# A change to a kernel

A Trainium2 kernel in Tile. Each change is traced through the code before it is run; then its result is given, and at the end why.

## The inputs

From the reference program:

~~~python
D_MODEL = 1024
BATCH = 1
SEQ = 256
DEPTH = 2
HEAD_DIM = 64
N_HEADS_DIFF = 8
N_HEADS_MOBA = 8
DIFF_HALF = HEAD_DIM // 2
MOBA_BLOCK = 256
MOBA_TOPK = 3
MOBA_Q_CHUNK = 64
ATTN_Q_BLOCK = 128
GMLP_CHUNK = 128
GMLP_GROUPS = 8
GMLP_WIDTH = 512
CONV_CH = 512
CONV_KERNEL = 31
D_FF = -(-8 * D_MODEL // (3 * 256)) * 256
ROPE_THETA = 10000.0
EPS = 1e-6
N_EVEN = (DEPTH + 1) // 2
N_ODD = DEPTH // 2
EVEN_IN = 3 * N_HEADS_DIFF * HEAD_DIM + 3 * N_HEADS_MOBA * HEAD_DIM
EVEN_OUT = (N_HEADS_DIFF + N_HEADS_MOBA) * HEAD_DIM
ODD_IN = 2 * GMLP_WIDTH + 2 * CONV_CH
ODD_OUT = GMLP_WIDTH + CONV_CH
kernel_name = "hybrid_diffattn_moba_gmlp_conformer_block"
_first_inputs = setup_inputs
_narrow_inputs = setup_inputs
~~~

The reference program's inputs, by name, type and shape:

~~~text
x: float32 [1, 256, 1024]
attn_norm_g: float32 [2, 1024]
ffn_norm_g: float32 [2, 1024]
ffn_w_in: float32 [2, 1024, 5632]
ffn_w_out: float32 [2, 2816, 1024]
even_w_in: float32 [1, 1024, 3072]
even_w_out: float32 [1, 1024, 1024]
diff_q_norm_g: float32 [1, 32]
diff_k_norm_g: float32 [1, 32]
diff_lambda_q1: float32 [1, 32]
diff_lambda_k1: float32 [1, 32]
diff_lambda_q2: float32 [1, 32]
diff_lambda_k2: float32 [1, 32]
diff_subln_g: float32 [1, 64]
moba_q_norm_g: float32 [1, 64]
moba_k_norm_g: float32 [1, 64]
odd_w_in: float32 [1, 1024, 2048]
odd_b_in: float32 [1, 2048]
odd_w_out: float32 [1, 1024, 1024]
gmlp_ln_g: float32 [1, 512]
gmlp_ln_b: float32 [1, 512]
gmlp_w_s: float32 [1, 8, 128, 128]
gmlp_b_s: float32 [1, 8, 128]
conv_w: float32 [1, 31, 512]
conv_b: float32 [1, 512]
conv_ln_g: float32 [1, 512]
conv_ln_b: float32 [1, 512]
~~~

## The kernel

This version passes the check below.

~~~python
import math
from contextlib import ExitStack
import numpy as np
import concourse.bass as bass
import concourse.tile as tile
from concourse import mybir
from concourse.masks import make_identity
from concourse._compat import with_exitstack
F32 = mybir.dt.float32
FR = mybir.dt.float32r
AF = mybir.ActivationFunctionType
ALU = mybir.AluOpType
AX = mybir.AxisListType
P = 128
S = 256
D = 1024
KT = D // P
MT = S // P
FF = 2816
FT = FF // P
NH = 8
EPS = 1e-6
NEG = -3.0e38
TAPS = 31
LAMBDA_INIT = 0.8 - 0.6 * math.exp(-0.3 * 0)
class Weights:
    def __init__(self, halves, per, axis):
        self.halves, self.per, self.axis = halves, per, axis
    def at(self, i, cols=None):
        if self.axis == "k":
            return tuple(h[:, i % self.per, :] for h in self.halves[i // self.per])
        return tuple(h[:, i, :] for h in self.halves[cols])
@with_exitstack
def trunk_kernel(ctx: ExitStack, tc: tile.TileContext, a: dict, out: bass.AP):
    nc = tc.nc
    consts = ctx.enter_context(tc.tile_pool(name="consts", bufs=1))
    wraw = ctx.enter_context(tc.tile_pool(name="wraw", bufs=3))
    wsplit = ctx.enter_context(tc.tile_pool(name="wsplit", bufs=9))
    act = ctx.enter_context(tc.tile_pool(name="act", bufs=1))
    small = ctx.enter_context(tc.tile_pool(name="small", bufs=4))
    pmm = ctx.enter_context(tc.tile_pool(name="pmm", bufs=4, space=bass.MemoryType.PSUM))
    def mm_bank():
        return pmm.tile([P, 512], F32, name="mm")
    def scratch():
        return act.tile([P, 512], F32, name="scr", tag="scr", bufs=6)
    xs = act.tile([P, MT, D], F32, name="xs")
    def load_x(m):
        nc.sync.dma_start(xs[:, m, :], a["x"][0, m * P:(m + 1) * P, :])
    load_x(0)
    def load_w(src, shape, axis, pieces=1, lo_engine=None):
        rows_, cols = shape
        n = rows_ * cols
        raw = wraw.tile([P, 2048], F32, name="raw")
        rv = raw[:, :n].rearrange("p (a b) -> p a b", a=rows_)
        step = rows_ // pieces
        for i in range(pieces):
            nc.sync.dma_start(rv[:, i * step:(i + 1) * step, :], src[:, i * step:(i + 1) * step, :])
        halves = []
        for f in range(2):
            hi = wsplit.tile([P, 1024], FR, name="whi")
            lo = wsplit.tile([P, 1024], FR, name="wlo")
            if axis == "k":
                part, hr = rv[:, f * rows_ // 2:(f + 1) * rows_ // 2, :], rows_ // 2
            else:
                part, hr = rv[:, :, f * cols // 2:(f + 1) * cols // 2], rows_
            hv = hi[:, :n // 2].rearrange("p (a b) -> p a b", a=hr)
            lv = lo[:, :n // 2].rearrange("p (a b) -> p a b", a=hr)
            nc.scalar.activation(hv, part, AF.Copy)
            (lo_engine or nc.vector).tensor_tensor(lv, part, hv.bitcast(F32), op=ALU.subtract)
            halves.append((hv, lv))
        return Weights(halves, rows_ // 2, axis)
    def passes(ps, lhs, rhs, first, last):
        nc.tensor.matmul(ps, lhs[0], rhs[0], start=first, stop=False)
        nc.tensor.matmul(ps, lhs[0], rhs[1], start=False, stop=False)
        nc.tensor.matmul(ps, lhs[1], rhs[0], start=False, stop=last)
    def split(hi, lo, src):
        nc.scalar.activation(hi, src, AF.Copy)
        nc.vector.tensor_tensor(lo, src, hi.bitcast(F32), op=ALU.subtract)
    ident = consts.tile([P, P], F32, name="ident")
    make_identity(nc, ident)
    vec_src = (
        ("attn_g", a["attn_norm_g"][0].rearrange("(k p) -> k p", p=P)),
        ("b_in", a["odd_b_in"][0].rearrange("(k p) -> k p", p=P)),
        ("conv_b", a["conv_b"][0].rearrange("(k p) -> k p", p=P)),
        ("cln_g", a["conv_ln_g"][0].rearrange("(k p) -> k p", p=P)),
        ("cln_b", a["conv_ln_b"][0].rearrange("(k p) -> k p", p=P)),
        ("ln_g", a["gmlp_ln_g"][0].rearrange("(k p) -> k p", p=P)),
        ("ln_b", a["gmlp_ln_b"][0].rearrange("(k p) -> k p", p=P)),
    )
    rows = {}
    at = 0
    for name, src in vec_src:
        rows[name] = at
        at += src.shape[0]
    nvec = at
    assert nvec <= 64
    vec_rows = act.tile([64, P], F32, name="vec_rows")
    vec = consts.tile([P, 64], F32, name="vec")
    def load_vecs(names, queue):
        for name, src in vec_src:
            if name in names:
                queue.dma_start(vec_rows[rows[name]:rows[name] + src.shape[0], :], src)
    def col(name, i):
        return vec[:, rows[name] + i:rows[name] + i + 1]
    def bcast(ap, parts=P):
        return bass.AP(tensor=ap.tensor, offset=ap.offset, ap=[[0, parts]] + [list(x) for x in ap.ap])
    neg_half = consts.tile([P, 16], F32, name="neg_half")
    nc.gpsimd.memset(neg_half, -0.5)
    mask = consts.tile([P, S], F32, name="mask")
    nc.gpsimd.memset(mask, 0.0)
    nc.gpsimd.affine_select(out=mask[:, P:], in_=mask[:, P:], compare_op=ALU.is_ge, fill=NEG, base=0,
                            pattern=[[-1, P]], channel_multiplier=1)
    load_vecs(("attn_g",), nc.scalar)
    def rsqrt_mean(dst, ss, n, width):
        t = small.tile([P, width], F32, name="ms", tag=f"ms{width}")
        nc.vector.tensor_scalar(t, ss, 1.0 / n, EPS, op0=ALU.mult, op1=ALU.add)
        nc.gpsimd.tensor_tensor(dst, t, neg_half[:, :width], op=ALU.pow)
    def row_factor(m):
        ss = small.tile([P, 2], F32, name="ss")
        for n in range(2):
            nc.scalar.activation(scratch(), xs[:, m, n * 512:(n + 1) * 512], AF.Square, accum_out=ss[:, n:n + 1])
        t = small.tile([P, 2], F32, name="st2")
        nc.vector.tensor_scalar(t[:, 0:1], ss[:, 0:1], ss[:, 1:2], 1.0 / D, op0=ALU.add, op1=ALU.mult)
        nc.vector.tensor_scalar(t[:, 1:2], t[:, 0:1], EPS, None, op0=ALU.add)
        r = small.tile([P, 1], F32, name="rm")
        nc.gpsimd.tensor_tensor(r, t[:, 1:2], neg_half[:, :1], op=ALU.pow)
        return r
    def new_xT():
        return (act.tile([P, KT, S], FR, name="xT_hi", tag="xT_hi"), act.tile([P, KT, S], FR, name="xT_lo", tag="xT_lo"))
    def gain_rows(src):
        g = act.tile([P, D], F32, name="gB", tag="gB", bufs=1)
        nc.scalar.dma_start(g, bcast(src))
        return g
    def normed_T(m, xT, gB, ptag):
        r = row_factor(m)
        ms = slice(m * P, (m + 1) * P)
        for n in range(2):
            xn = scratch()
            nc.vector.scalar_tensor_tensor(xn, xs[:, m, n * 512:(n + 1) * 512], r, gB[:, n * 512:(n + 1) * 512],
                                           op0=ALU.mult, op1=ALU.mult)
            pt = ptag()
            for j in range(4):
                nc.tensor.transpose(pt[:, j * P:(j + 1) * P], xn[:, j * P:(j + 1) * P], ident)
            split(xT[0][:, 4 * n:4 * n + 4, ms], xT[1][:, 4 * n:4 * n + 4, ms], pt.rearrange("p (a b) -> p a b", b=P))
    def rows_w(src, k0, kn):
        return src[k0 * P:(k0 + kn) * P, :].rearrange("(k p) n -> p k n", p=P)
    def out_step(lhs, w, k, i, m, n, ps, first, last):
        ms = slice(m * P, (m + 1) * P)
        wt = w.at(i)
        passes(ps, (lhs[0][:, k, ms], lhs[1][:, k, ms]),
               (wt[0][:, n * 512:(n + 1) * 512], wt[1][:, n * 512:(n + 1) * 512]), first, last)
    def residual(m, pss):
        for n in range(2):
            ns = slice(n * 512, (n + 1) * 512)
            nc.vector.tensor_tensor(xs[:, m, ns], pss[m][n], xs[:, m, ns], op=ALU.add)
    def acc4():
        return [[mm_bank() for _ in range(2)] for _ in range(MT)]
    def out_tail(src, lhs, k0, nk, pss, finish, first=False):
        ws = [load_w(rows_w(src, k, 2), (2, D), "k") for k in range(k0, k0 + nk, 2)]
        for m in range(MT):
            for n in range(2):
                for k in range(k0, k0 + nk):
                    out_step(lhs, ws[(k - k0) // 2], k, (k - k0) % 2, m, n, pss[m][n], first and k == k0, k == k0 + nk - 1)
            finish(m)
    def ffn(layer, xT, fp, ptag, next_finish):
        w_in = a["ffn_w_in"][layer]
        hT = (fp.tile([P, FT, S], FR, name="hT_hi"), fp.tile([P, FT, S], FR, name="hT_lo"))
        def load_in(c0, axis):
            return load_w(w_in[:, c0:c0 + 256].rearrange("(k p) n -> p k n", p=P), (KT, 256), axis)
        wg, wu = load_in(0, "k"), load_in(FF, "k")
        for m in range(MT):
            ms = slice(m * P, (m + 1) * P)
            ps = mm_bank()
            for i, w in enumerate((wg, wu)):
                for k in range(KT):
                    passes(ps[:, i * 256:(i + 1) * 256], (xT[0][:, k, ms], xT[1][:, k, ms]), w.at(k), k == 0, k == KT - 1)
            sg = scratch()
            nc.scalar.activation(sg[:, :256], ps[:, :256], AF.Silu)
            nc.vector.tensor_tensor(sg[:, 256:], ps[:, 256:], sg[:, :256], op=ALU.mult)
            pt = ptag()
            for f in range(2):
                nc.tensor.transpose(pt[:, f * P:(f + 1) * P], sg[:, 256 + f * P:256 + (f + 1) * P], ident)
            split(hT[0][:, 0:2, ms], hT[1][:, 0:2, ms], pt[:, :256].rearrange("p (a b) -> p a b", b=P))
        for j in range(1, FT // 2):
            banks = []
            for part in range(2):
                w = load_in(part * FF + j * 256, "c")
                ps = mm_bank()
                for f in range(2):
                    for k in range(KT):
                        passes(ps[:, f * S:(f + 1) * S], w.at(k, f), (xT[0][:, k, :], xT[1][:, k, :]), k == 0, k == KT - 1)
                banks.append(ps)
            sg = scratch()
            nc.scalar.activation(sg, banks[0], AF.Silu)
            h = scratch()
            nc.vector.tensor_tensor(h, banks[1], sg, op=ALU.mult)
            split(hT[0][:, 2 * j:2 * j + 2, :].rearrange("p a b -> p (a b)"),
                  hT[1][:, 2 * j:2 * j + 2, :].rearrange("p a b -> p (a b)"), h)
        pss = acc4()
        w_out = a["ffn_w_out"][layer]
        for k0 in range(0, FT - 4, 2):
            w = load_w(rows_w(w_out, k0, 2), (2, D), "k")
            for m in range(MT):
                for i in range(2):
                    for n in range(2):
                        out_step(hT, w, k0 + i, i, m, n, pss[m][n], k0 + i == 0, False)
        out_tail(w_out, hT, FT - 4, 4, pss, lambda m: (residual(m, pss), next_finish(m)))
    xT = new_xT()
    rx = []
    with tc.tile_pool(name="attn", bufs=1) as ap, tc.tile_pool(name="pat", bufs=1, space=bass.MemoryType.PSUM) as pat:
        def tq():
            return pat.tile([P, 512], F32, name="tq", tag="tq", bufs=3)
        pt = tq()
        nc.tensor.transpose(pt[:, :8], vec_rows[:8, :], ident[:8, :8])
        nc.vector.tensor_copy(vec[:, :8], pt[:, :8])
        w_in = a["even_w_in"][0]
        def load_in(c0, k0, pieces=1):
            return load_w(w_in[k0 * P:(k0 + 4) * P, c0:c0 + 512].rearrange("(k p) n -> p k n", p=P), (4, 512), "k", pieces)
        w_dk = [load_in(512, 0, 2)]
        load_x(1)
        w_dk.append(load_in(512, 4))
        for m in range(MT):
            ms = slice(m * P, (m + 1) * P)
            for n in range(2):
                pt = tq()
                for j in range(4):
                    nc.tensor.transpose(pt[:, j * P:(j + 1) * P], xs[:, m, (4 * n + j) * P:(4 * n + j + 1) * P], ident)
                for j in range(4):
                    k = 4 * n + j
                    g = col("attn_g", k)
                    nc.scalar.activation(xT[0][:, k, ms], pt[:, j * P:(j + 1) * P], AF.Copy, scale=g)
                    nc.vector.scalar_tensor_tensor(xT[1][:, k, ms], pt[:, j * P:(j + 1) * P], g, xT[0][:, k, ms].bitcast(F32),
                                                   op0=ALU.mult, op1=ALU.subtract)
            rx.append(row_factor(m))
        rope = consts.tile([P, MT, 192], F32, name="rope")
        nc.gpsimd.dma_start(rope, a["rope"].rearrange("(m p) c -> p m c", p=P))
        gC, gS = {}, {}
        for name, src, n, c0 in (("dk", "diff_k_norm_g", 32, 0), ("dq", "diff_q_norm_g", 32, 0),
                                 ("mk", "moba_k_norm_g", 64, 64), ("mq", "moba_q_norm_g", 64, 64)):
            h = n // 2
            g = ap.tile([P, n], F32, name=f"g_{name}")
            nc.gpsimd.dma_start(g, bcast(a[src][0]))
            gC[name] = ap.tile([P, MT, n], F32, name=f"gC_{name}")
            gS[name] = ap.tile([P, MT, n], F32, name=f"gS_{name}")
            for m in range(MT):
                nc.gpsimd.tensor_tensor(gC[name][:, m, :], g, rope[:, m, c0:c0 + n], op=ALU.mult)
                nc.gpsimd.tensor_tensor(gS[name][:, m, :h], g[:, h:], rope[:, m, c0 + n:c0 + n + h], op=ALU.mult)
                nc.gpsimd.tensor_tensor(gS[name][:, m, h:], g[:, :h], rope[:, m, c0 + n + h:c0 + 2 * n], op=ALU.mult)
        lvec = ap.tile([P, 4, 32], F32, name="lvec")
        for i, name in enumerate(("diff_lambda_q1", "diff_lambda_k1", "diff_lambda_q2", "diff_lambda_k2")):
            nc.gpsimd.dma_start(lvec[:, i, :], bcast(a[name][0]))
        sub_rows = ap.tile([1, 2, 64], F32, name="sub_rows")
        nc.gpsimd.dma_start(sub_rows[:, 0, :], a["diff_subln_g"])
        nc.gpsimd.dma_start(sub_rows[:, 1, :], a["diff_subln_g"])
        cT = (ap.tile([P, KT, S], FR, name="cT_hi"), ap.tile([P, KT, S], FR, name="cT_lo"))
        def project(ws, m):
            ps = mm_bank()
            ms = slice(m * P, (m + 1) * P)
            for k in range(KT):
                passes(ps, (xT[0][:, k, ms], xT[1][:, k, ms]), ws[k // 4].at(k % 4), k == 0, k == KT - 1)
            return ps
        T, scales = {}, {}
        def qk_prep(name, ps, m, n, want_scaled):
            nh = 512 // n
            h = n // 2
            if name not in T:
                T[name] = ap.tile([P, 4, S], F32, name=f"T_{name}")
                scales[name] = []
            dT = T[name]
            sq = scratch()
            nc.scalar.activation(sq, ps, AF.Square, scale=rx[m])
            t1 = scratch()
            t2 = scratch()
            psv = ps.rearrange("p (a b) -> p a b", b=n)
            t1v = t1.rearrange("p (a b) -> p a b", b=n)
            t2v = t2.rearrange("p (a b) -> p a b", b=n)
            c = gC[name][:, m, None, :].to_broadcast([P, nh, n])
            s = gS[name][:, m, None, :].to_broadcast([P, nh, n])
            ss = small.tile([P, 16], F32, name="ssh")
            nc.vector.tensor_reduce(ss[:, :nh], sq.rearrange("p (a b) -> p a b", b=n), axis=AX.X, op=ALU.add)
            ms_ = small.tile([P, 16], F32, name="msh")
            nc.vector.tensor_scalar(ms_[:, :nh], ss[:, :nh], 1.0 / n, EPS, op0=ALU.mult, op1=ALU.add)
            rs = ap.tile([P, 16], F32, name="rsh", tag="rsh", bufs=4)
            nc.gpsimd.tensor_tensor(rs[:, :nh], ms_[:, :nh], neg_half[:, :nh], op=ALU.pow)
            nc.vector.scalar_tensor_tensor(t1v, psv, rx[m], c, op0=ALU.mult, op1=ALU.mult)
            nc.vector.scalar_tensor_tensor(t2v[:, :, :h], psv[:, :, h:], rx[m], s[:, :, :h], op0=ALU.mult, op1=ALU.mult)
            nc.vector.scalar_tensor_tensor(t2v[:, :, h:], psv[:, :, :h], rx[m], s[:, :, h:], op0=ALU.mult, op1=ALU.mult)
            nc.vector.tensor_tensor(t1, t1, t2, op=ALU.add)
            if want_scaled:
                nc.vector.tensor_tensor(t1v, t1v, rs[:, :nh, None].to_broadcast([P, nh, n]), op=ALU.mult)
            else:
                sc = ap.tile([P, 16], F32, name="sc_neg", tag="sc_neg", bufs=4)
                nc.vector.tensor_scalar(sc[:, :nh], rs[:, :nh], -(n ** -0.5), None, op0=ALU.mult)
                scales[name].append(sc)
            pt = tq()
            for j in range(4):
                nc.tensor.transpose(pt[:, j * P:(j + 1) * P], t1[:, j * P:(j + 1) * P], ident)
            nc.scalar.activation(dT[:, :, m * P:(m + 1) * P], pt.rearrange("p (a b) -> p a b", b=P), AF.Copy)
        V = {"dv": [], "mv": []}
        def v_prep(name, ps, m):
            v = ap.tile([P, 512], F32, name=name, tag=name, bufs=2)
            nc.scalar.activation(v, ps, AF.Copy, scale=rx[m])
            V[name].append(v)
        def scores(qT, kT, rows_, j, m, sc, ps, e, nmax, sums):
            kn = (m + 1) * P
            nc.tensor.matmul(ps, qT[rows_, j, m * P:(m + 1) * P], kT[rows_, j, :kn], start=True, stop=True)
            sm = ap.tile([P, S], F32, name="sm", tag="sm", bufs=2)
            nc.vector.tensor_tensor_reduce(sm[:, :kn], ps, mask[:, S - kn:], sc, 3.0e38, ALU.add, ALU.min, nmax)
            nc.scalar.activation(e, sm[:, :kn], AF.Exp, bias=nmax, scale=-1.0, accum_out=sums)
        def pv(w, m, v, h, po):
            kb = m + 1
            pt = tq()
            for b in range(kb):
                nc.tensor.transpose(pt[:, b * P:(b + 1) * P], w[:, b * P:(b + 1) * P], ident)
            wT = ap.tile([P, S], F32, name="wT", tag="wT", bufs=3)
            nc.scalar.activation(wT[:, :kb * P], pt[:, :kb * P], AF.Copy)
            for b in range(kb):
                nc.tensor.matmul(po, wT[:, b * P:(b + 1) * P], v[b][:, h * 64:(h + 1) * 64], start=b == 0, stop=b == kb - 1)
        def heads_T(o, m, j0, scale):
            pt = tq()
            for j in range(4):
                nc.tensor.transpose(pt[:, j * P:(j + 1) * P], o[:, j * P:(j + 1) * P], ident)
            ms = slice(m * P, (m + 1) * P)
            ptv = pt.rearrange("p (a b) -> p a b", b=P)
            hi, lo = cT[0][:, j0:j0 + 4, ms], cT[1][:, j0:j0 + 4, ms]
            if scale is None:
                split(hi, lo, ptv)
            else:
                nc.scalar.activation(hi, ptv, AF.Copy, scale=scale)
                nc.vector.scalar_tensor_tensor(lo, ptv, scale, hi.bitcast(F32), op0=ALU.mult, op1=ALU.subtract)
        def diff_head(m, h, po, r, neg_lam):
            kn = (m + 1) * P
            ps = tq()
            sums = small.tile([P, 2], F32, name="dsum")
            nmax = small.tile([P, 2], F32, name="dmax")
            es = []
            for i in range(2):
                e = ap.tile([P, S], F32, name="e", tag="e", bufs=5)
                r0 = (h % 2) * 64 + i * 32
                scores(T["dq"], T["dk"], slice(r0, r0 + 32), h // 2, m, scales["dq"][m][:, 2 * h + i:2 * h + i + 1],
                       ps[:, i * kn:(i + 1) * kn], e[:, :kn], nmax[:, i:i + 1], sums[:, i:i + 1])
                es.append(e)
            nc.vector.reciprocal(r[:, h, :], sums)
            c = small.tile([P, 1], F32, name="dc")
            nc.vector.scalar_tensor_tensor(c, sums[:, 0:1], neg_lam, r[:, h, 1:2], op0=ALU.mult, op1=ALU.mult)
            nc.vector.scalar_tensor_tensor(es[0][:, :kn], es[1][:, :kn], c, es[0][:, :kn], op0=ALU.mult, op1=ALU.add)
            pv(es[0], m, V["dv"], h, po[:, h * 64:(h + 1) * 64])
        def diff_out(m, po, r, sub_g):
            o = scratch()
            ov = o.rearrange("p (a b) -> p a b", b=64)
            nc.vector.tensor_tensor(ov, po.rearrange("p (a b) -> p a b", b=64), r[:, :, 0:1].to_broadcast([P, NH, 64]),
                                    op=ALU.mult)
            sq = scratch()
            nc.scalar.activation(sq, o, AF.Square)
            ss = small.tile([P, NH], F32, name="oss")
            nc.vector.tensor_reduce(ss, sq.rearrange("p (a b) -> p a b", b=64), axis=AX.X, op=ALU.add)
            rs = small.tile([P, NH], F32, name="ors")
            rsqrt_mean(rs, ss, 64, NH)
            nc.vector.tensor_tensor(ov, ov, rs[:, :, None].to_broadcast([P, NH, 64]), op=ALU.mult)
            heads_T(o, m, 0, sub_g)
        def moba_head(m, h, po, sums, nmax):
            kn = (m + 1) * P
            ps = tq()
            e = ap.tile([P, S], F32, name="e", tag="e", bufs=5)
            r0 = (h % 2) * 64
            scores(T["mq"], T["mk"], slice(r0, r0 + 64), h // 2, m, scales["mq"][m][:, h:h + 1], ps[:, :kn], e[:, :kn],
                   nmax[:, h:h + 1], sums[:, h:h + 1])
            pv(e, m, V["mv"], h, po[:, h * 64:(h + 1) * 64])
        def moba_out(m, po, sums):
            r = small.tile([P, NH], F32, name="mr")
            nc.vector.reciprocal(r, sums)
            o = scratch()
            nc.vector.tensor_tensor(o.rearrange("p (a b) -> p a b", b=64), po.rearrange("p (a b) -> p a b", b=64),
                                    r[:, :, None].to_broadcast([P, NH, 64]), op=ALU.mult)
            heads_T(o, m, 4, None)
        def qk_steps(name, c0, n, want_scaled, ws=None):
            for m in range(MT):
                if m == 0 and ws is None:
                    ws = [load_in(c0, 0), load_in(c0, 4)]
                qk_prep(name, project(ws, m), m, n, want_scaled)
                yield
        def v_steps(name, c0):
            for m in range(MT):
                if m == 0:
                    ws = [load_in(c0, 0), load_in(c0, 4)]
                v_prep(name, project(ws, m), m)
                yield
        for _ in qk_steps("dk", 512, 32, True, w_dk):
            pass
        for _ in qk_steps("dq", 0, 32, False):
            pass
        lsum = ap.tile([P, 4], F32, name="lsum")
        ljunk = ap.tile([P, 32], F32, name="ljunk")
        for i in range(2):
            nc.vector.tensor_tensor_reduce(ljunk, lvec[:, 2 * i, :], lvec[:, 2 * i + 1, :], 1.0, 0.0,
                                           ALU.mult, ALU.add, lsum[:, i:i + 1])
        lexp = ap.tile([P, 2], F32, name="lexp")
        nc.scalar.activation(lexp, lsum[:, 0:2], AF.Exp)
        neg_lam = ap.tile([P, 1], F32, name="neg_lam")
        nc.vector.tensor_tensor(lsum[:, 2:3], lexp[:, 1:2], lexp[:, 0:1], op=ALU.subtract)
        nc.vector.tensor_scalar(neg_lam, lsum[:, 2:3], -LAMBDA_INIT, None, op0=ALU.add)
        sub_g = ap.tile([P, 1], F32, name="sub_g")
        pt = tq()
        nc.tensor.transpose(pt[:, :1], sub_rows.rearrange("o a b -> o (a b)"), ident[:1, :1])
        nc.vector.tensor_scalar(sub_g, pt[:, :1], 1.0 - LAMBDA_INIT, None, op0=ALU.mult)
        for _ in v_steps("dv", 1024):
            pass
        def chain(*gens):
            for g in gens:
                yield from g
        filler = chain(qk_steps("mk", 2048, 64, True), qk_steps("mq", 1536, 64, False), v_steps("mv", 2560))
        step = 0
        for m in range(MT):
            po = pat.tile([P, 512], F32, name="po", tag="po")
            r = ap.tile([P, NH, 2], F32, name="dr", tag="dr", bufs=2)
            for h in range(NH):
                diff_head(m, h, po, r, neg_lam)
                step += 1
                if step % 5 in (1, 3):
                    next(filler, None)
            diff_out(m, po, r, sub_g)
        for _ in filler:
            pass
        gB = gain_rows(a["ffn_norm_g"][0])
        w_out = a["even_w_out"][0]
        pss = acc4()
        def out_steps():
            for k0 in range(0, 4, 2):
                w = load_w(rows_w(w_out, k0, 2), (2, D), "k")
                for i in range(2):
                    for m in range(MT):
                        for n in range(2):
                            out_step(cT, w, k0 + i, i, m, n, pss[m][n], k0 + i == 0, False)
                        yield
        filler = out_steps()
        for m in range(MT):
            po = pat.tile([P, 512], F32, name="po", tag="po")
            sums = ap.tile([P, NH], F32, name="msum", tag="msum", bufs=2)
            nmax = ap.tile([P, NH], F32, name="mmax", tag="mmax", bufs=2)
            for h in range(NH):
                moba_head(m, h, po, sums, nmax)
                if h % 2:
                    next(filler, None)
            moba_out(m, po, sums)
        xT = new_xT()
        def finish(m):
            residual(m, pss)
            normed_T(m, xT, gB, tq)
        out_tail(w_out, cT, 4, 4, pss, finish)
    wsT = consts.tile([P, NH, P], F32, name="wsT")
    biasT = consts.tile([P, 4, P], F32, name="biasT")
    cw = consts.tile([P, TAPS, 4], F32, name="cw")
    bv = consts.tile([P, 512], F32, name="bv")
    ones = consts.tile([P, P], F32, name="ones")
    mean_w = consts.tile([P, P], F32, name="mean_w")
    def odd_setup(ptag):
        load_vecs([n for n, _ in vec_src if n != "attn_g"], nc.gpsimd)
        pt = ptag()
        nc.tensor.transpose(pt[:, :nvec], vec_rows[:nvec, :], ident[:nvec, :nvec])
        nc.vector.tensor_copy(vec[:, 8:nvec], pt[:, 8:nvec])
        nc.gpsimd.dma_start(bv, bcast(a["odd_b_in"][0, 512:1024]))
        nc.gpsimd.memset(ones, 1.0)
        nc.gpsimd.memset(mean_w, 1.0 / 512)
        for g0 in range(0, NH, 4):
            ws = scratch()
            nc.gpsimd.dma_start(ws.rearrange("p (a b) -> p a b", b=P), a["gmlp_w_s"][0, g0:g0 + 4].rearrange("g t s -> t g s"))
            pt = ptag()
            for g in range(4):
                nc.tensor.transpose(pt[:, g * P:(g + 1) * P], ws[:, g * P:(g + 1) * P], ident)
            nc.scalar.activation(wsT[:, g0:g0 + 4, :], pt.rearrange("p (a b) -> p a b", b=P), AF.Copy)
        nc.gpsimd.affine_select(out=wsT, in_=wsT, compare_op=ALU.is_ge, fill=0.0, base=0,
                                pattern=[[0, NH], [1, P]], channel_multiplier=-1)
        bs = scratch()
        for h in range(2):
            src = a["gmlp_b_s"][0, h:, :]
            nc.gpsimd.dma_start(bs[h * 64:(h + 1) * 64, :].rearrange("p (a b) -> p a b", b=P),
                                bass.AP(tensor=src.tensor, offset=src.offset, ap=[[0, 64], [2 * P, 4], [1, P]]))
        pr = ptag()
        for g in range(NH):
            h = g % 2
            nc.tensor.matmul(pr[h * 64:(h + 1) * 64, (g // 2) * P:(g // 2 + 1) * P], ones[:, :64], wsT[:, g, :],
                             start=True, stop=True)
        for p in range(4):
            nc.vector.scalar_tensor_tensor(biasT[:, p, :], pr[:, p * P:(p + 1) * P], col("ln_b", p),
                                           bs[:, p * P:(p + 1) * P], op0=ALU.mult, op1=ALU.add)
        cw_rows = scratch()
        nc.gpsimd.dma_start(cw_rows[:TAPS * 4, :P], a["conv_w"][0].rearrange("t (k p) -> (t k) p", p=P))
        pt = ptag()
        nc.tensor.transpose(pt[:, :TAPS * 4], cw_rows[:TAPS * 4, :P], ident[:TAPS * 4, :TAPS * 4])
        nc.vector.tensor_copy(cw.rearrange("p a b -> p (a b)"), pt[:, :TAPS * 4])
    xT_odd = None
    with tc.tile_pool(name="ffn0", bufs=1) as fp, tc.tile_pool(name="pf0", bufs=1, space=bass.MemoryType.PSUM) as pf:
        def tq():
            return pf.tile([P, 512], F32, name="tq", tag="tq", bufs=3)
        state = {}
        def finish(m):
            if m == 0:
                state["xT"] = new_xT()
                state["gB"] = gain_rows(a["attn_norm_g"][1])
            normed_T(m, state["xT"], state["gB"], tq)
        odd_setup(tq)
        ffn(0, xT, fp, tq, finish)
        xT = state["xT"]
    with tc.tile_pool(name="odd", bufs=1) as op, tc.tile_pool(name="pod", bufs=1, space=bass.MemoryType.PSUM) as pod:
        def tq():
            return pod.tile([P, 512], F32, name="tq", tag="tq", bufs=2)
        w_in = a["odd_w_in"][0]
        cT = (op.tile([P, KT, S], FR, name="oT_hi"), op.tile([P, KT, S], FR, name="oT_lo"))
        def project_T(c0, **kw):
            w = load_w(w_in[:, c0:c0 + 256].rearrange("(k p) n -> p k n", p=P), (KT, 256), "c", **kw)
            ps = mm_bank()
            for f in range(2):
                for k in range(KT):
                    passes(ps[:, f * S:(f + 1) * S], w.at(k, f), (xT[0][:, k, :], xT[1][:, k, :]), k == 0, k == KT - 1)
            return ps
        gn = op.tile([P, MT, 512], F32, name="gn")
        w_gv = [load_w(w_in[k0 * P:(k0 + 4) * P, 512:1024].rearrange("(k p) n -> p k n", p=P), (4, 512), "k") for k0 in (0, 4)]
        def gv_steps(m):
            ps = mm_bank()
            ms = slice(m * P, (m + 1) * P)
            for k in range(KT):
                passes(ps, (xT[0][:, k, ms], xT[1][:, k, ms]), w_gv[k // 4].at(k % 4), k == 0, k == KT - 1)
            gv = scratch()
            nc.vector.tensor_tensor(gv, ps, bv, op=ALU.add)
            nc.scalar.activation(gv, gv, AF.Gelu_apprx_tanh)
            st = small.tile([P, 6], F32, name="st")
            nc.vector.bn_stats(st, gv)
            mv_ = small.tile([P, 2], F32, name="mv_")
            nc.vector.bn_aggr(mv_, st)
            rs = small.tile([P, 1], F32, name="gvr")
            rsqrt_mean(rs, mv_[:, 1:2], 1, 1)
            nc.vector.tensor_scalar(gn[:, m, :], gv, mv_[:, 0:1], rs, op0=ALU.subtract, op1=ALU.mult)
        gv_steps(0)
        cpad = op.tile([P, 4, S + TAPS - 1], F32, name="cpad")
        nc.gpsimd.memset(cpad[:, :, :TAPS - 1], 0.0)
        conv = op.tile([P, 4, S], F32, name="conv")
        cacc = [pod.tile([P, 512], F32, name=f"cv{i}") for i in range(2)]
        for j in range(2):
            pa = project_T(1024 + j * 256)
            pg = project_T(1536 + j * 256)
            for f in range(2):
                ct = 2 * j + f
                sgm = scratch()[:, :S]
                nc.scalar.activation(sgm, pg[:, f * S:(f + 1) * S], AF.Sigmoid, bias=col("b_in", 12 + ct))
                nc.vector.scalar_tensor_tensor(cpad[:, ct, TAPS - 1:], pa[:, f * S:(f + 1) * S], col("b_in", 8 + ct), sgm,
                                               op0=ALU.add, op1=ALU.mult)
            for t in range(TAPS):
                for f in range(2):
                    ct = 2 * j + f
                    acc = cacc[f][:, j * S:(j + 1) * S]
                    if t == 0:
                        nc.vector.tensor_scalar(acc, cpad[:, ct, 0:S], cw[:, 0, ct:ct + 1], col("conv_b", ct),
                                                op0=ALU.mult, op1=ALU.add)
                    else:
                        nc.vector.scalar_tensor_tensor(conv[:, ct, :] if t == TAPS - 1 else acc, cpad[:, ct, t:t + S],
                                                       cw[:, t, ct:ct + 1], acc, op0=ALU.mult, op1=ALU.add)
        gv_steps(1)
        guT = op.tile([P, 4, S], F32, name="guT")
        for j in range(2):
            pu = project_T(j * 256, lo_engine=nc.gpsimd)
            for f in range(2):
                nc.scalar.activation(guT[:, 2 * j + f, :], pu[:, f * S:(f + 1) * S], AF.Gelu_apprx_tanh,
                                     bias=col("b_in", 2 * j + f))
        for p in range(4):
            pg = tq()
            for c in range(MT):
                for h in range(2):
                    g = 2 * p + h
                    nc.tensor.matmul(pg[h * 64:(h + 1) * 64, c * P:(c + 1) * P], gn[:, c, g * 64:(g + 1) * 64],
                                     wsT[:, g, :], start=True, stop=True)
            sgt = scratch()
            nc.scalar.activation(sgt[:, :S], pg[:, :S], AF.Copy, scale=col("ln_g", p))
            nc.gpsimd.tensor_tensor(sgt[:, :S].rearrange("p (a b) -> p a b", b=P), sgt[:, :S].rearrange("p (a b) -> p a b", b=P),
                                    biasT[:, p, None, :].to_broadcast([P, MT, P]), op=ALU.add)
            nc.gpsimd.tensor_tensor(sgt[:, :S], sgt[:, :S], guT[:, p, :], op=ALU.mult)
            nc.scalar.activation(cT[0][:, p, :], sgt[:, :S], AF.Copy)
            nc.gpsimd.tensor_tensor(cT[1][:, p, :], sgt[:, :S], cT[0][:, p, :].bitcast(F32), op=ALU.subtract)
        gB = gain_rows(a["ffn_norm_g"][1])
        w_out = a["odd_w_out"][0]
        pss = acc4()
        for k0 in range(0, 4, 2):
            w = load_w(rows_w(w_out, k0, 2), (2, D), "k", lo_engine=nc.gpsimd)
            for m in range(MT):
                for i in range(2):
                    for n in range(2):
                        out_step(cT, w, k0 + i, i, m, n, pss[m][n], k0 + i == 0, False)
        for m in range(MT):
            ms = slice(m * P, (m + 1) * P)
            pm = tq()
            for ct in range(4):
                nc.tensor.matmul(pm[:, :P], mean_w, conv[:, ct, ms], start=ct == 0, stop=ct == 3)
            cm = scratch()
            cmv = cm.rearrange("p (a b) -> p a b", b=P)
            nc.vector.tensor_tensor(cmv, conv[:, :, ms], pm[:, None, :P].to_broadcast([P, 4, P]), op=ALU.subtract)
            csq = scratch()
            nc.scalar.activation(csq, cm, AF.Square)
            for ct in range(4):
                nc.tensor.matmul(pm[:, 256:257], csq[:, ct * P:(ct + 1) * P], ones[:, 0:1], start=ct == 0, stop=ct == 3)
            rs = small.tile([P, 1], F32, name="cvr")
            rsqrt_mean(rs, pm[:, 256:257], 512, 1)
            dg = op.tile([P, P], F32, name="dg", tag="dg", bufs=2)
            nc.vector.tensor_scalar(dg, ident, rs, None, op0=ALU.mult)
            pb = tq()
            nc.tensor.matmul(pb[:, :P], ones, dg, start=True, stop=True)
            nc.vector.tensor_tensor(cmv, cmv, pb[:, None, :P].to_broadcast([P, 4, P]), op=ALU.mult)
            dT = scratch()
            for ct in range(4):
                nc.scalar.activation(dT[:, ct * P:(ct + 1) * P], cm[:, ct * P:(ct + 1) * P], AF.Silu,
                                     scale=col("cln_g", ct), bias=col("cln_b", ct))
            split(cT[0][:, 4:, ms], cT[1][:, 4:, ms], dT.rearrange("p (a b) -> p a b", b=P))
        xT2 = new_xT()
        def finish(m):
            residual(m, pss)
            normed_T(m, xT2, gB, tq)
        out_tail(w_out, cT, 4, 4, pss, finish)
    with tc.tile_pool(name="ffn1", bufs=1) as fp, tc.tile_pool(name="pf1", bufs=1, space=bass.MemoryType.PSUM) as pf:
        def tq():
            return pf.tile([P, 512], F32, name="tq", tag="tq", bufs=3)
        def finish(m):
            for n in range(2):
                nc.sync.dma_start(out[0, m * P:(m + 1) * P, n * 512:(n + 1) * 512], xs[:, m, n * 512:(n + 1) * 512])
        ffn(1, xT2, fp, tq, finish)
def _rope_table():
    cols = []
    for dim in (32, 64):
        inv = (1.0 / (np.float32(10000.0) ** (np.arange(0, dim, 2, dtype=np.float32) / np.float32(dim)))).astype(np.float32)
        ang = (np.arange(S, dtype=np.float32)[:, None] * inv[None, :]).astype(np.float32)
        c, s = np.cos(ang).astype(np.float32), np.sin(ang).astype(np.float32)
        cols += [c, c, -s, s]
    return np.ascontiguousarray(np.concatenate(cols, axis=1))
_INS = ['x', 'attn_norm_g', 'ffn_norm_g', 'ffn_w_in', 'ffn_w_out', 'even_w_in', 'even_w_out',
        'diff_q_norm_g', 'diff_k_norm_g', 'diff_lambda_q1', 'diff_lambda_k1', 'diff_lambda_q2',
        'diff_lambda_k2', 'diff_subln_g', 'moba_q_norm_g', 'moba_k_norm_g', 'odd_w_in', 'odd_b_in',
        'odd_w_out', 'gmlp_ln_g', 'gmlp_ln_b', 'gmlp_w_s', 'gmlp_b_s', 'conv_w', 'conv_b', 'conv_ln_g',
        'conv_ln_b']
def kernel(**inputs):
    import concourse.bacc as bacc
    from concourse.bass_utils import run_bass_kernel_spmd as run
    nc = bacc.Bacc("TRN2", target_bir_lowering=False, num_devices=1)
    arrays, args = {}, {}
    for name in _INS:
        arrays[f"in_{name}"] = np.ascontiguousarray(inputs[name])
    arrays["in_rope"] = _rope_table()
    for name, v in arrays.items():
        args[name[3:]] = nc.dram_tensor(name, v.shape, mybir.dt.from_np(v.dtype), kind="ExternalInput").ap()
    out = nc.dram_tensor("out_0", (1, S, D), F32, kind="ExternalOutput").ap()
    with tile.TileContext(nc) as tc:
        trunk_kernel(tc, args, out)
    r = run(nc, [arrays], core_ids=[0])
    return r.results[0]["out_0"]
~~~

## The check

Each version is built for the chip and then run in the instruction-level simulator with its race detector on. The run must end, and the outputs must be finite and agree with the reference within bounds. A version can fail by a data race, a semaphore race, a deadlock, NaN or inf, wrong values, a read of memory that it has not written, or a refusal by the build. The simulator fills memory that was never written with NaN and refuses most reads of bytes that still belong to an earlier tile. Tile gives a tile its slot at its first write; tiles of one tag take their slots in the order in which the code first writes them, while other ready work may be reordered; a deadlock over slots is found when the kernel is built. The race detector takes semaphore waits and drains, with what follows from them, as order. Queue order serves between TensorE's matmuls and transposes, except in the row-tile case below; on another engine it does not order a compute instruction's write after an earlier compute instruction's read, whatever the distance. It also counts as data races, when nothing orders them, two engines on one PSUM bank and 32-partition quadrant, reads included; two matmuls from different row tiles of one tiling mode into one bank and quadrant; and two Pool instructions in which different Q7 cores both read or both write the same 16 partitions, the cores being counted from each operand's start partition. A wait on an engine's compute instruction covers its earlier compute instructions. Most reads of SBUF or PSUM bytes last written under another tensor's name are refused, padding included.

## Change 1, to the kernel above

~~~diff
--- before.py
+++ after.py
@@ -35,7 +35,7 @@
     nc = tc.nc
     consts = ctx.enter_context(tc.tile_pool(name="consts", bufs=1))
     wraw = ctx.enter_context(tc.tile_pool(name="wraw", bufs=3))
-    wsplit = ctx.enter_context(tc.tile_pool(name="wsplit", bufs=9))
+    wsplit = ctx.enter_context(tc.tile_pool(name="wsplit", bufs=8))
     act = ctx.enter_context(tc.tile_pool(name="act", bufs=1))
     small = ctx.enter_context(tc.tile_pool(name="small", bufs=4))
     pmm = ctx.enter_context(tc.tile_pool(name="pmm", bufs=4, space=bass.MemoryType.PSUM))
@@ -232,13 +232,13 @@
                     nc.vector.scalar_tensor_tensor(xT[1][:, k, ms], pt[:, j * P:(j + 1) * P], g, xT[0][:, k, ms].bitcast(F32),
                                                    op0=ALU.mult, op1=ALU.subtract)
             rx.append(row_factor(m))
-        rope = consts.tile([P, MT, 192], F32, name="rope")
+        rope = scratch()[:, :MT * 192].rearrange("p (a b) -> p a b", a=MT)
         nc.gpsimd.dma_start(rope, a["rope"].rearrange("(m p) c -> p m c", p=P))
         gC, gS = {}, {}
         for name, src, n, c0 in (("dk", "diff_k_norm_g", 32, 0), ("dq", "diff_q_norm_g", 32, 0),
                                  ("mk", "moba_k_norm_g", 64, 64), ("mq", "moba_q_norm_g", 64, 64)):
             h = n // 2
-            g = ap.tile([P, n], F32, name=f"g_{name}")
+            g = scratch()[:, :n]
             nc.gpsimd.dma_start(g, bcast(a[src][0]))
             gC[name] = ap.tile([P, MT, n], F32, name=f"gC_{name}")
             gS[name] = ap.tile([P, MT, n], F32, name=f"gS_{name}")
@@ -246,19 +246,13 @@
                 nc.gpsimd.tensor_tensor(gC[name][:, m, :], g, rope[:, m, c0:c0 + n], op=ALU.mult)
                 nc.gpsimd.tensor_tensor(gS[name][:, m, :h], g[:, h:], rope[:, m, c0 + n:c0 + n + h], op=ALU.mult)
                 nc.gpsimd.tensor_tensor(gS[name][:, m, h:], g[:, :h], rope[:, m, c0 + n + h:c0 + 2 * n], op=ALU.mult)
-        lvec = ap.tile([P, 4, 32], F32, name="lvec")
+        lvec = scratch()[:, :P].rearrange("p (a b) -> p a b", a=4)
         for i, name in enumerate(("diff_lambda_q1", "diff_lambda_k1", "diff_lambda_q2", "diff_lambda_k2")):
             nc.gpsimd.dma_start(lvec[:, i, :], bcast(a[name][0]))
-        sub_rows = ap.tile([1, 2, 64], F32, name="sub_rows")
+        sub_rows = scratch()[:1, :P].rearrange("p (a b) -> p a b", a=2)
         nc.gpsimd.dma_start(sub_rows[:, 0, :], a["diff_subln_g"])
         nc.gpsimd.dma_start(sub_rows[:, 1, :], a["diff_subln_g"])
         cT = (ap.tile([P, KT, S], FR, name="cT_hi"), ap.tile([P, KT, S], FR, name="cT_lo"))
-        def project(ws, m):
-            ps = mm_bank()
-            ms = slice(m * P, (m + 1) * P)
-            for k in range(KT):
-                passes(ps, (xT[0][:, k, ms], xT[1][:, k, ms]), ws[k // 4].at(k % 4), k == 0, k == KT - 1)
-            return ps
         T, scales = {}, {}
         def qk_prep(name, ps, m, n, want_scaled):
             nh = 512 // n
@@ -301,21 +295,89 @@
             v = ap.tile([P, 512], F32, name=name, tag=name, bufs=2)
             nc.scalar.activation(v, ps, AF.Copy, scale=rx[m])
             V[name].append(v)
-        def scores(qT, kT, rows_, j, m, sc, ps, e, nmax, sums):
+        def weights(qT, kT, sc, m, f, u, banks, n):
             kn = (m + 1) * P
-            nc.tensor.matmul(ps, qT[rows_, j, m * P:(m + 1) * P], kT[rows_, j, :kn], start=True, stop=True)
-            sm = ap.tile([P, S], F32, name="sm", tag="sm", bufs=2)
-            nc.vector.tensor_tensor_reduce(sm[:, :kn], ps, mask[:, S - kn:], sc, 3.0e38, ALU.add, ALU.min, nmax)
-            nc.scalar.activation(e, sm[:, :kn], AF.Exp, bias=nmax, scale=-1.0, accum_out=sums)
-        def pv(w, m, v, h, po):
+            parts = len(banks)
+            e = ap.tile([P, 2, 2, S], F32, name="e", tag="e", bufs=3)
+            sums = small.tile([P, 4], F32, name="sums", tag="sums", bufs=6)
+            nmax = small.tile([P, 4], F32, name="nmax")
+            for i, ps in enumerate(banks):
+                rows_ = slice(f * 64 + i * n, f * 64 + (i + 1) * n)
+                for b in range(2):
+                    nc.tensor.matmul(ps[:, b * kn:(b + 1) * kn], qT[rows_, 2 * u + b, m * P:(m + 1) * P],
+                                     kT[rows_, 2 * u + b, :kn], start=True, stop=True)
+            for i, ps in enumerate(banks):
+                sm = ap.tile([P, 2, S], F32, name="sm", tag="sm", bufs=2)
+                for b in range(2):
+                    q = 2 * i + b
+                    h = parts * (4 * u + 2 * b + f) + i
+                    nc.vector.tensor_tensor_reduce(sm[:, b, :kn], ps[:, b * kn:(b + 1) * kn], mask[:, S - kn:], sc[:, h:h + 1],
+                                                   3.0e38, ALU.add, ALU.min, nmax[:, q:q + 1])
+                    nc.scalar.activation(e[:, i, b, :kn], sm[:, b, :kn], AF.Exp, bias=nmax[:, q:q + 1], scale=-1.0,
+                                         accum_out=sums[:, q:q + 1])
+            return e, sums
+        def transposed(e, m):
             kb = m + 1
             pt = tq()
-            for b in range(kb):
-                nc.tensor.transpose(pt[:, b * P:(b + 1) * P], w[:, b * P:(b + 1) * P], ident)
-            wT = ap.tile([P, S], F32, name="wT", tag="wT", bufs=3)
-            nc.scalar.activation(wT[:, :kb * P], pt[:, :kb * P], AF.Copy)
-            for b in range(kb):
-                nc.tensor.matmul(po, wT[:, b * P:(b + 1) * P], v[b][:, h * 64:(h + 1) * 64], start=b == 0, stop=b == kb - 1)
+            for f in range(2):
+                for b in range(kb):
+                    nc.tensor.transpose(pt[:, (f * kb + b) * P:(f * kb + b + 1) * P], e[:, 0, f, b * P:(b + 1) * P], ident)
+            wT = ap.tile([P, 512], F32, name="wT", tag="wT", bufs=2)
+            nc.scalar.activation(wT[:, :2 * kb * P], pt[:, :2 * kb * P], AF.Copy)
+            return wT
+        def values(wT, m, f, u, v, po):
+            kb = m + 1
+            for i in range(2):
+                h = 4 * u + 2 * i + f
+                for b in range(kb):
+                    nc.tensor.matmul(po[:, h * 64:(h + 1) * 64], wT[:, (i * kb + b) * P:(i * kb + b + 1) * P],
+                                     v[b][:, h * 64:(h + 1) * 64], start=b == 0, stop=b == kb - 1)
+        class DiffPair:
+            def __init__(self, m, p, po, r):
+                self.m, self.f, self.u, self.last, self.po, self.r = m, p % 2, p // 2, p == 3, po, r
+            def start(self):
+                m, f, u = self.m, self.f, self.u
+                kn = (m + 1) * P
+                self.e, sums = weights(T["dq"], T["dk"], scales["dq"][m], m, f, u, [tq(), mm_bank()], 32)
+                sv = sums.rearrange("p (a b) -> p a b", a=2)
+                rv = self.r[:, :, 2 * u:2 * u + 2, f]
+                nc.vector.reciprocal(rv, sv)
+                c = small.tile([P, 2], F32, name="dc")
+                nc.vector.scalar_tensor_tensor(c, sv[:, 0, :], neg_lam, rv[:, 1, :], op0=ALU.mult, op1=ALU.mult)
+                for f in range(2):
+                    nc.vector.scalar_tensor_tensor(self.e[:, 0, f, :kn], self.e[:, 1, f, :kn], c[:, f:f + 1], self.e[:, 0, f, :kn],
+                                                   op0=ALU.mult, op1=ALU.add)
+            def middle(self):
+                self.wT = transposed(self.e, self.m)
+            def end(self):
+                values(self.wT, self.m, self.f, self.u, V["dv"], self.po)
+                if self.last:
+                    diff_out(self.m, self.po, self.r)
+        class MobaPair:
+            def __init__(self, m, p, po, r):
+                self.m, self.f, self.u, self.last, self.po, self.r = m, p % 2, p // 2, p == 3, po, r
+            def start(self):
+                m, f, u = self.m, self.f, self.u
+                self.e, sums = weights(T["mq"], T["mk"], scales["mq"][m], m, f, u, [tq()], 64)
+                nc.vector.reciprocal(self.r[:, 2 * u:2 * u + 2, f], sums[:, :2])
+            def middle(self):
+                self.wT = transposed(self.e, self.m)
+            def end(self):
+                values(self.wT, self.m, self.f, self.u, V["mv"], self.po)
+                if self.last:
+                    moba_out(self.m, self.po, self.r)
+        def run_units(units, filler, share):
+            for t in range(len(units) + 2):
+                if t >= 2:
+                    units[t - 2].end()
+                if 1 <= t <= len(units):
+                    units[t - 1].middle()
+                if t < len(units):
+                    units[t].start()
+                    for _ in range(share(units[t])):
+                        next(filler, None)
+            for _ in filler:
+                pass
         def heads_T(o, m, j0, scale):
             pt = tq()
             for j in range(4):
@@ -328,27 +390,10 @@
             else:
                 nc.scalar.activation(hi, ptv, AF.Copy, scale=scale)
                 nc.vector.scalar_tensor_tensor(lo, ptv, scale, hi.bitcast(F32), op0=ALU.mult, op1=ALU.subtract)
-        def diff_head(m, h, po, r, neg_lam):
-            kn = (m + 1) * P
-            ps = tq()
-            sums = small.tile([P, 2], F32, name="dsum")
-            nmax = small.tile([P, 2], F32, name="dmax")
-            es = []
-            for i in range(2):
-                e = ap.tile([P, S], F32, name="e", tag="e", bufs=5)
-                r0 = (h % 2) * 64 + i * 32
-                scores(T["dq"], T["dk"], slice(r0, r0 + 32), h // 2, m, scales["dq"][m][:, 2 * h + i:2 * h + i + 1],
-                       ps[:, i * kn:(i + 1) * kn], e[:, :kn], nmax[:, i:i + 1], sums[:, i:i + 1])
-                es.append(e)
-            nc.vector.reciprocal(r[:, h, :], sums)
-            c = small.tile([P, 1], F32, name="dc")
-            nc.vector.scalar_tensor_tensor(c, sums[:, 0:1], neg_lam, r[:, h, 1:2], op0=ALU.mult, op1=ALU.mult)
-            nc.vector.scalar_tensor_tensor(es[0][:, :kn], es[1][:, :kn], c, es[0][:, :kn], op0=ALU.mult, op1=ALU.add)
-            pv(es[0], m, V["dv"], h, po[:, h * 64:(h + 1) * 64])
-        def diff_out(m, po, r, sub_g):
+        def diff_out(m, po, r):
             o = scratch()
             ov = o.rearrange("p (a b) -> p a b", b=64)
-            nc.vector.tensor_tensor(ov, po.rearrange("p (a b) -> p a b", b=64), r[:, :, 0:1].to_broadcast([P, NH, 64]),
+            nc.vector.tensor_tensor(ov, po.rearrange("p (a b) -> p a b", b=64), r[:, 0, :, :].rearrange("p a b -> p (a b)")[:, :, None].to_broadcast([P, NH, 64]),
                                     op=ALU.mult)
             sq = scratch()
             nc.scalar.activation(sq, o, AF.Square)
@@ -358,39 +403,43 @@
             rsqrt_mean(rs, ss, 64, NH)
             nc.vector.tensor_tensor(ov, ov, rs[:, :, None].to_broadcast([P, NH, 64]), op=ALU.mult)
             heads_T(o, m, 0, sub_g)
-        def moba_head(m, h, po, sums, nmax):
-            kn = (m + 1) * P
-            ps = tq()
-            e = ap.tile([P, S], F32, name="e", tag="e", bufs=5)
-            r0 = (h % 2) * 64
-            scores(T["mq"], T["mk"], slice(r0, r0 + 64), h // 2, m, scales["mq"][m][:, h:h + 1], ps[:, :kn], e[:, :kn],
-                   nmax[:, h:h + 1], sums[:, h:h + 1])
-            pv(e, m, V["mv"], h, po[:, h * 64:(h + 1) * 64])
-        def moba_out(m, po, sums):
-            r = small.tile([P, NH], F32, name="mr")
-            nc.vector.reciprocal(r, sums)
+        def moba_out(m, po, r):
             o = scratch()
             nc.vector.tensor_tensor(o.rearrange("p (a b) -> p a b", b=64), po.rearrange("p (a b) -> p a b", b=64),
-                                    r[:, :, None].to_broadcast([P, NH, 64]), op=ALU.mult)
+                                    r.rearrange("p a b -> p (a b)")[:, :, None].to_broadcast([P, NH, 64]), op=ALU.mult)
             heads_T(o, m, 4, None)
+        def project(ws, m):
+            ps = mm_bank()
+            ms = slice(m * P, (m + 1) * P)
+            for k in range(KT):
+                passes(ps, (xT[0][:, k, ms], xT[1][:, k, ms]), ws[k // 4].at(k % 4), k == 0, k == KT - 1)
+                if k < KT - 1:
+                    yield None
+            yield ps
         def qk_steps(name, c0, n, want_scaled, ws=None):
             for m in range(MT):
                 if m == 0 and ws is None:
                     ws = [load_in(c0, 0), load_in(c0, 4)]
-                qk_prep(name, project(ws, m), m, n, want_scaled)
+                for ps in project(ws, m):
+                    if ps is None:
+                        yield
+                qk_prep(name, ps, m, n, want_scaled)
                 yield
         def v_steps(name, c0):
             for m in range(MT):
                 if m == 0:
                     ws = [load_in(c0, 0), load_in(c0, 4)]
-                v_prep(name, project(ws, m), m)
+                for ps in project(ws, m):
+                    if ps is None:
+                        yield
+                v_prep(name, ps, m)
                 yield
         for _ in qk_steps("dk", 512, 32, True, w_dk):
             pass
         for _ in qk_steps("dq", 0, 32, False):
             pass
         lsum = ap.tile([P, 4], F32, name="lsum")
-        ljunk = ap.tile([P, 32], F32, name="ljunk")
+        ljunk = scratch()[:, :32]
         for i in range(2):
             nc.vector.tensor_tensor_reduce(ljunk, lvec[:, 2 * i, :], lvec[:, 2 * i + 1, :], 1.0, 0.0,
                                            ALU.mult, ALU.add, lsum[:, i:i + 1])
@@ -409,39 +458,29 @@
             for g in gens:
                 yield from g
         filler = chain(qk_steps("mk", 2048, 64, True), qk_steps("mq", 1536, 64, False), v_steps("mv", 2560))
-        step = 0
+        units = []
         for m in range(MT):
             po = pat.tile([P, 512], F32, name="po", tag="po")
-            r = ap.tile([P, NH, 2], F32, name="dr", tag="dr", bufs=2)
-            for h in range(NH):
-                diff_head(m, h, po, r, neg_lam)
-                step += 1
-                if step % 5 in (1, 3):
-                    next(filler, None)
-            diff_out(m, po, r, sub_g)
-        for _ in filler:
-            pass
+            r = ap.tile([P, 2, NH // 2, 2], F32, name="dr", tag="dr", bufs=2)
+            units += [DiffPair(m, p, po, r) for p in range(4)]
+        run_units(units, filler, lambda u: 5 + 2 * u.m)
         gB = gain_rows(a["ffn_norm_g"][0])
         w_out = a["even_w_out"][0]
         pss = acc4()
         def out_steps():
             for k0 in range(0, 4, 2):
                 w = load_w(rows_w(w_out, k0, 2), (2, D), "k")
-                for i in range(2):
-                    for m in range(MT):
+                for m in range(MT):
+                    for i in range(2):
                         for n in range(2):
                             out_step(cT, w, k0 + i, i, m, n, pss[m][n], k0 + i == 0, False)
-                        yield
-        filler = out_steps()
+                            yield
+        units = []
         for m in range(MT):
             po = pat.tile([P, 512], F32, name="po", tag="po")
-            sums = ap.tile([P, NH], F32, name="msum", tag="msum", bufs=2)
-            nmax = ap.tile([P, NH], F32, name="mmax", tag="mmax", bufs=2)
-            for h in range(NH):
-                moba_head(m, h, po, sums, nmax)
-                if h % 2:
-                    next(filler, None)
-            moba_out(m, po, sums)
+            r = ap.tile([P, NH // 2, 2], F32, name="mr", tag="mr", bufs=2)
+            units += [MobaPair(m, p, po, r) for p in range(4)]
+        run_units(units, out_steps(), lambda u: 2)
         xT = new_xT()
         def finish(m):
             residual(m, pss)
~~~

### Trace

1. Hunks in order.
- `wsplit` goes from 9 to 8 slots for each of `whi` and `wlo`.
- `rope`, the four `g`, `lvec`, `sub_rows` and later `ljunk` move to the tag `scr` (6 slots of 512 fp32).
- `project` becomes a generator defined later.
- `scores`/`pv` become `weights`/`transposed`/`values`, with `e` [P,2,2,S]×3, `sm` [P,2,S]×2, `wT` [P,512]×2, and small tags `sums` and `nmax`.
- `DiffPair`, `MobaPair` and `run_units` pipeline the work over three trips. Diff scores use one `tq` and one `mm` bank.
- `r` becomes [P,2,4,2] for diff and [P,4,2] for moba.
- `out_steps` swaps its m and i loops and yields per matmul triple.

2. Can eight weight slots deadlock? Each `load_w` takes two `whi` and two `wlo`. `w_dk` holds 4, the `dq` loads hold 4, and the `dv` loads wait for the `dk` matmuls, which are earlier on TensorE. In the odd layer `w_gv` holds 4 until `gv_steps(1)`; `pa` and `pg` take 2 each, making 8. For j=1 `pa` needs two back, and those belong to j=0 matmuls already written. `out_tail` holds 4. Every release comes from earlier work, so no cycle forms.

3. Do seven held `scr` tiles block six slots? After the `row_factor` tiles the first writes run `rope`, `g_dk`, `g_dq`, `g_mk`, `g_mq`, `lvec`: six. `sub_rows` is the seventh. It needs one release, and `g_dk` is dead after its Pool multiplies `gC`/`gS`, which depend only on `rope` and `g_dk` and are written earlier. Next come `sq`, `t1`, `t2` of `qk_prep`. `lvec` and `sub_rows` stay until the lambda code, leaving 4 slots for a set of 3. `ljunk` then takes one while `lvec` and `sub_rows` live. This moves.

4. Shapes of those views. `rope` uses 2×192=384 of 512 columns; the highest column read is `c0 + 2 * n` = 64+128 = 192. `lvec` has 128 columns as 4×32, all four filled by DMA before the reduce. `sub_rows` is one partition, 2×64, both halves written; the transpose reads `[1,128]` only. No column of the reused slot outside these is read.

5. Does `project` return the right thing? For k=0..6 it yields None, and after k=7 it does `yield ps`. In `qk_steps`, `if ps is None: yield` gives seven yields, then `ps` is the bank, the loop ends, `qk_prep` runs, and one yield follows: 8 per m, 16 per generator, 48 for the chain. The share `5 + 2 * u.m` gives 4·5+4·7=48, and the remainder is drained by `for _ in filler`. So `V["mv"]`, `T["mq"]` and `scales["mq"]` are complete before any `MobaPair`. `xT` is rebound only after that.

6. `mm` slots: the filler's bank is held across yields, and each diff `start` takes another. First write and last use of the latter lie inside `start`, on matmuls and the Vector reduces. With 4 slots there is room. The moba phase holds all four in `acc4()`, but `MobaPair` passes `[tq()]` only. An open filler group is not touched by another `start=True`, since live tiles have separate banks.

7. Head indexing. `h = parts * (4 * u + 2 * b + f) + i`. For p=1 (f=1,u=0), b=1, i=1, diff: 2·3+1=7, head 3, half 1. `T` block is `2*u+b`=1, rows 64+32..96: the second half of head 3. For p=3, b=1, i=1: 2·7+1=15, last of 16 columns. Moba with parts=1, p=3, b=1 gives head 7, rows 64..128. `values` uses `4*u+2*i+f`, with `i` meaning b, and columns `(i*kb+b)*P` as `transposed` laid them out; kb=2 fills 512 columns, kb=1 fills 256, and only those are copied and read.

8. Reciprocals. `sums` column q=2i+b; `sv` is [P,2,2] in (i,b), and `rv = r[:, :, 2u:2u+2, f]` is also (i,b). Flattened `r[:, 0]` is (2u+b)·2+f = h, which `diff_out` needs. `c` is sums0·neg_lam·r1 per b, then `e[:,0,f]` receives e1·c+e0; the loop `f` shadows the member index after its last use. Moba reads only `sums[:, :2]`, the columns it wrote. All eight heads of `r` are filled by the four units before `last`.

9. Row tiles: do halves i=0 and i=1 collide? They start on partitions 32 apart, so they are different row tiles, and the PSUM page of the Trainium skill says two TensorE writes from different row tiles of one tiling mode into one bank and quadrant at the same time collide. Here i=0 goes to `tq()` and i=1 to `mm_bank()`, two banks. The two b matmuls share rows, hence a row tile, at columns 0 and kn; 2·256=512 fp32 is exactly one bank. A later tile in either slot is written only after the Vector reads released it, and those reads follow the matmuls by semaphore. The race closes.

10. `po` has one slot, and both tiles are created before any unit runs. The slot is taken at first write: m=0 at t=2, its `diff_out` at t=5 (unit 3 `end`), m=1 first at t=6. Moba's first `po` write is at its t=2, after diff t=9. `values` closes each head's group before opening the next, so clearing written-bits in the bank harms no finished data. `start` at trip t, `middle` at t+1 and `end` at t+2 keep at most two `e` and two `wT` live: 3 and 2 slots.

11. `out_steps` order: 16 yields against 8 units × 2. Each `pss[m][n]` starts at k=0 and continues through 1, 2, 3, then `out_tail` 4..7 stops it. It reads `cT` blocks 0–3, whose writes came from `diff_out` earlier; TensorE waits at most.

12. Space: `e` +7168, `sm` +2048, `wT` +1024 = +10240 bytes. Removed are `wsplit` 8192, `rope` 1536, the `g` tiles 768, `lvec` 512, `sub_rows` 512, `ljunk` 128: 11648. The small `sums`, `nmax` and `mr` tiles roughly replace `dsum`, `dmax`, `msum`, `mmax` and the old `mr`. The attention phase shrinks by over 1 KiB; the others shrink more.

13. Operands: `tensor_tensor_reduce` has one PSUM input, Pool sees only SBUF, and all Vector and Pool operands start at partition 0. In-place `e` updates are same-address. The closures `neg_lam` and `sub_g` are bound before the units run.

14. Weighing: no fault found. The riskiest new access is the pair of diff half-head matmuls from different row tiles, closed by `[tq(), mm_bank()]`; next is the seven-tile load on `scr`, closed by the early release of `g_dk`. The forecast is a pass.

Verdict before the run: it passes the check (chance of passing: 88 in 100).

### Result

The version passed the check.

## Why change 1 passed

A near version failed with a data race:

~~~text
PsumBankConflict: PSUM bank conflict (core 0): PE WRITE(tq_546) and the earlier PE WRITE(tq_546) both use PSUM bank 6, partitions 0-31, and nothing orders them: the earlier instruction is PE instruction #179 and engine PE is only synchronized with PE instructions through #126. PSUM collision: two Tensor Engine matmuls from different row tiles (stationary operands at SBUF partitions 0 and 64, tiling mode 32x128) write the same PSUM bank quadrant (partitions 0-127 and 0-127) without ordering. The PE array runs different row tiles of one tiling mode concurrently; on trn2 this is NRT error 1004 (PSUM_COLLISION) at 4 or more fp32 columns per matmul and silently wrong sums at 1-2 columns.
[cut]
~~~

From that version to this one (the hunks that bear on the fault; 6 others are left out):

~~~diff
--- before.py
+++ after.py
@@ -303,16 +303,16 @@
             nmax = small.tile([P, 4], F32, name="nmax")
             for i, ps in enumerate(banks):
-                for f in range(2):
-                    rows_ = slice(f * 64 + i * n, f * 64 + (i + 1) * n)
-                    nc.tensor.matmul(ps[:, f * kn:(f + 1) * kn], qT[rows_, p, m * P:(m + 1) * P], kT[rows_, p, :kn],
-                                     start=True, stop=True)
+                rows_ = slice(f * 64 + i * n, f * 64 + (i + 1) * n)
+                for b in range(2):
+                    nc.tensor.matmul(ps[:, b * kn:(b + 1) * kn], qT[rows_, 2 * u + b, m * P:(m + 1) * P],
+                                     kT[rows_, 2 * u + b, :kn], start=True, stop=True)
             for i, ps in enumerate(banks):
                 sm = ap.tile([P, 2, S], F32, name="sm", tag="sm", bufs=2)
-                for f in range(2):
-                    q = 2 * i + f
-                    h = parts * (2 * p + f) + i
-                    nc.vector.tensor_tensor_reduce(sm[:, f, :kn], ps[:, f * kn:(f + 1) * kn], mask[:, S - kn:], sc[:, h:h + 1],
+                for b in range(2):
+                    q = 2 * i + b
+                    h = parts * (4 * u + 2 * b + f) + i
+                    nc.vector.tensor_tensor_reduce(sm[:, b, :kn], ps[:, b * kn:(b + 1) * kn], mask[:, S - kn:], sc[:, h:h + 1],
                                                    3.0e38, ALU.add, ALU.min, nmax[:, q:q + 1])
-                    nc.scalar.activation(e[:, i, f, :kn], sm[:, f, :kn], AF.Exp, bias=nmax[:, q:q + 1], scale=-1.0,
+                    nc.scalar.activation(e[:, i, b, :kn], sm[:, b, :kn], AF.Exp, bias=nmax[:, q:q + 1], scale=-1.0,
                                          accum_out=sums[:, q:q + 1])
             return e, sums
@@ -326,20 +326,20 @@
             nc.scalar.activation(wT[:, :2 * kb * P], pt[:, :2 * kb * P], AF.Copy)
             return wT
-        def values(wT, m, p, v, po):
+        def values(wT, m, f, u, v, po):
             kb = m + 1
-            for f in range(2):
-                h = 2 * p + f
+            for i in range(2):
+                h = 4 * u + 2 * i + f
                 for b in range(kb):
-                    nc.tensor.matmul(po[:, h * 64:(h + 1) * 64], wT[:, (f * kb + b) * P:(f * kb + b + 1) * P],
+                    nc.tensor.matmul(po[:, h * 64:(h + 1) * 64], wT[:, (i * kb + b) * P:(i * kb + b + 1) * P],
                                      v[b][:, h * 64:(h + 1) * 64], start=b == 0, stop=b == kb - 1)
         class DiffPair:
             def __init__(self, m, p, po, r):
-                self.m, self.p, self.po, self.r = m, p, po, r
+                self.m, self.f, self.u, self.last, self.po, self.r = m, p % 2, p // 2, p == 3, po, r
             def start(self):
-                m, p = self.m, self.p
+                m, f, u = self.m, self.f, self.u
                 kn = (m + 1) * P
-                self.e, sums = weights(T["dq"], T["dk"], scales["dq"][m], m, p, [tq(), mm_bank()], 32)
+                self.e, sums = weights(T["dq"], T["dk"], scales["dq"][m], m, f, u, [tq(), mm_bank()], 32)
                 sv = sums.rearrange("p (a b) -> p a b", a=2)
-                rv = self.r[:, :, 2 * p:2 * p + 2]
+                rv = self.r[:, :, 2 * u:2 * u + 2, f]
                 nc.vector.reciprocal(rv, sv)
                 c = small.tile([P, 2], F32, name="dc")
~~~

The weak place is the score matmuls in `weights`. All of one unit's matmuls are now written before any `tensor_tensor_reduce` reads a bank, so only queue order stands between the matmuls of one bank, and it does not serve across row tiles. Bank by bank they must therefore share a row tile.

The near version put `for f in range(2)` inside the bank loop, with `rows_ = slice(f * 64 + i * n, f * 64 + (i + 1) * n)`. With n = 32 and i = 0 the rows start at 0 and 64, both into one `tq`. That is the reported pair: `tq_546` twice, partitions 0 and 64, mode 32x128, PE synchronized only through #126 although the earlier write is #179. The rule is in the message; the PSUM page states it too.

Here `rows_` is fixed before `for b in range(2)`. Both matmuls of a bank read the same rows, of blocks `2 * u` and `2 * u + 1`, and write at columns 0 and kn. The halves i = 0 and i = 1, 32 partitions apart, keep separate banks through `[tq(), mm_bank()]`.

The original kernel wrote row tiles 0 and 32 (or 64 and 96) into one `ps`. There each `scores` call read the bank on Vector before the next matmul, which bank-level dependency tracking likely turned into a wait.

On a chip. No chip run of this version is shown, and a pass in the simulator leaves that open.

The trace in hindsight. The forecast was right. Step 9 decided it: "The two b matmuls share rows, hence a row tile", with separate banks for i. Step 14 credits only `[tq(), mm_bank()]`; the near version had that same list and failed, so the line fixing `rows_` outside the b loop carries equal weight.

One false step: step 7 writes "rows 64+32..96"; for f=1, i=1, n=32 the slice is 96 to 128. Its column and head numbers are right.

The recounts of steps 5 (48 yields), 11 (16) and 12 (+10240 against 11648 bytes) hold. The pass settles, for the checker, the doubts on weight slots, seven `scr` tiles and space. Step 3 leaned on slots being handed out as they free.

To carry over. When matmuls of one tiling mode on slices of the partition axis are batched ahead of the reads of their PSUM bank, with no wait or explicit drain between them, check for each bank and quadrant that every stationary operand starts at the same partition. Separate banks for one loop index do not protect the other index.
